# A change to a kernel

A Trainium2 kernel in Tile. Each change is traced through the code before it is run; then its result is given, and at the end why.

## The inputs

From the reference program:

~~~python
D_MODEL = 2048
BATCH = 1
SEQ = 256
DEPTH = 2
N_A_LAYERS = DEPTH // 2
N_B_LAYERS = DEPTH - N_A_LAYERS
NORM_EPS = 1e-6
RWKV_HEAD_SIZE = 64
RWKV_HEADS = D_MODEL // RWKV_HEAD_SIZE
DECAY_LORA = 96
AAA_LORA = 96
MV_LORA = 64
GN_EPS = 64e-5
NSA_HEADS = 16
NSA_GROUPS = 4
NSA_REP = NSA_HEADS // NSA_GROUPS
NSA_HEAD_DIM = D_MODEL // NSA_HEADS
NSA_WIDTH = NSA_HEADS * NSA_HEAD_DIM
KV_WIDTH = NSA_GROUPS * NSA_HEAD_DIM
N_BRANCH = 3
CMP_BLOCK = 32
CMP_STRIDE = 16
CMP_HIDDEN = 256
SEL_BLOCK = 64
SEL_TOP_N = 16
WINDOW = 512
Q_BLOCK = 64
ROPE_DIM = NSA_HEAD_DIM // 4
ROPE_THETA = 500000.0
NEG_INF = -1e30
FORCE_BONUS = 1e4
kernel_name = 'hybrid_rwkv7_nsa_yoco'
_drawn_inputs = setup_inputs
def setup_inputs(seed: int = 0) -> dict:
    key = jax.random.key(seed)
    ks = jax.random.split(key, 32)
    D = D_MODEL
    na, nb = N_A_LAYERS, N_B_LAYERS
    nv = max(na - 1, 0)
    nrm = lambda i, shape, s: jax.random.normal(ks[i], shape, jnp.float32) * s
    return {
        'x': nrm(0, (BATCH, SEQ, D), 1.0),
        'a_norm_g': 1.0 + nrm(1, (na, D), 0.02),
        'a_mu': jax.random.uniform(ks[2], (na, 6, D), jnp.float32),
        'a_w_rkvz': nrm(3, (na, 4, D, D), D ** -0.5),
        'a_w0': jax.random.uniform(ks[4], (na, D), jnp.float32, minval=-6.0, maxval=0.0),
        'a_w1': nrm(5, (na, D, DECAY_LORA), D ** -0.5),
        'a_w2': nrm(6, (na, DECAY_LORA, D), 0.1 * DECAY_LORA ** -0.5),
        'a_a0': nrm(7, (na, D), 0.1),
        'a_a1': nrm(8, (na, D, AAA_LORA), D ** -0.5),
        'a_a2': nrm(9, (na, AAA_LORA, D), 0.1 * AAA_LORA ** -0.5),
        'a_v0': nrm(10, (nv, D), 0.1),
        'a_v1': nrm(11, (nv, D, MV_LORA), D ** -0.5),
        'a_v2': nrm(12, (nv, MV_LORA, D), 0.1 * MV_LORA ** -0.5),
        'a_k_k': 0.85 + nrm(13, (na, D), 0.02),
        'a_k_a': 1.0 + nrm(14, (na, D), 0.02),
        'a_r_k': nrm(15, (na, RWKV_HEADS, RWKV_HEAD_SIZE), 0.1),
        'a_ln_g': 1.0 + nrm(16, (na, D), 0.02),
        'a_ln_b': nrm(17, (na, D), 0.02),
        'a_w_o': nrm(18, (na, D, D), D ** -0.5),
        'kv_norm_g': 1.0 + nrm(19, (D,), 0.02),
        'kv_w': nrm(20, (D, 6 * KV_WIDTH), D ** -0.5),
        'cmp_pe': nrm(21, (2, CMP_BLOCK, NSA_HEAD_DIM), 0.1),
        'cmp_w1': nrm(22, (2, CMP_BLOCK * NSA_HEAD_DIM, CMP_HIDDEN), (CMP_BLOCK * NSA_HEAD_DIM) ** -0.5),
        'cmp_w2': nrm(23, (2, CMP_HIDDEN, NSA_HEAD_DIM), CMP_HIDDEN ** -0.5),
        'b_norm_g': 1.0 + nrm(24, (nb, D), 0.02),
        'b_w_in': nrm(25, (nb, D, 2 * NSA_WIDTH + N_BRANCH * NSA_HEADS), D ** -0.5),
        'b_gate_b': nrm(26, (nb, N_BRANCH * NSA_HEADS), 0.1),
        'b_w_o': nrm(27, (nb, NSA_WIDTH, D), NSA_WIDTH ** -0.5),
        'final_g': 1.0 + nrm(28, (D,), 0.02),
    }
def setup_inputs(seed=0):
    import zlib
    import numpy as np
    out = dict(_drawn_inputs(seed))
    spreads = {}
    factors = {'a_norm_g': 2.949,
     'a_w1': 8.0,
     'a_w2': 8.0,
     'a_a0': 2.905,
     'a_a1': 3.117,
     'a_a2': 3.094,
     'a_k_k': 8.0,
     'a_k_a': 5.961,
     'a_ln_g': 6.762,
     'a_ln_b': 6.572,
     'kv_norm_g': 8.0,
     'cmp_pe': 3.892,
     'b_norm_g': 8.0,
     'b_gate_b': 8.0,
     'final_g': 2.738}
    for name, (base, spread) in spreads.items():
        noise = np.random.default_rng([zlib.crc32(name.encode()), seed]).standard_normal(out[name].shape)
        drawn = base * np.exp(spread * noise) if base else spread * noise
        out[name] = jnp.asarray(drawn.astype(out[name].dtype))
    for name, factor in factors.items():
        out[name] = (out[name] * factor).astype(out[name].dtype)
    return out
~~~

## The kernel

This version passes the check below. Parts that the changes do not touch are left out, as marked.

~~~python
import math
from contextlib import ExitStack
import numpy as np
import concourse.bass as bass
import concourse.tile as tile
from concourse import mybir
from concourse._compat import with_exitstack
F32 = mybir.dt.float32
F32R = mybir.dt.float32r
AF = mybir.ActivationFunctionType
OP = mybir.AluOpType
AX = mybir.AxisListType
PSUM = bass.MemoryType.PSUM
T, D, NK = 256, 2048, 16
LORA = 96
CH = 64
NCH = T // CH
DECAY = math.exp(-0.5)
NEG = -1e30
NCMP = 15
# ... lines 21 to 23 left out
SCALE = 128 ** -0.5
def _layout():
    p = np.arange(128)
    q = np.arange(64)
    f = {}
    f["ident"] = np.eye(128)
    f["bo"] = (p[:, None] // 64 == np.arange(2)[None])
    f["mi"] = (p % 64)[:, None] <= q[None]
    f["mst"] = (p % 64)[:, None] < q[None]
    f["rst"] = np.tile((np.arange(T) % CH != 0)[None], (128, 1))
    half_d = 16
    inv = (np.float32(500000.0) ** (-np.arange(half_d, dtype=np.float32) / np.float32(half_d))).astype(np.float32)
    pos = (np.arange(2)[None] * 128 + p[:, None]).astype(np.float32)
    ang = (pos[:, :, None] * inv[None, None]).astype(np.float32)
    f["cos"] = np.cos(ang.astype(np.float64)).reshape(128, 32)
    f["sin"] = np.sin(ang.astype(np.float64)).reshape(128, 32)
    angc = ((16.0 * (p % NCMP) + 31.0).astype(np.float32)[:, None] * inv[None]).astype(np.float32)
    f["ccos"] = np.cos(angc.astype(np.float64))
    f["csin"] = np.sin(angc.astype(np.float64))
    f["caus"] = np.where(p[None] <= p[:, None], 0.0, NEG)
    tt = np.arange(2)[None] * 128 + p[:, None]
    cend = 16 * np.arange(NCMP) + 31
    vis = cend[None, None] <= tt[:, :, None]
    f["vis"] = np.where(vis | ~vis.any(-1, keepdims=True), 0.0, NEG).reshape(128, 2 * NCMP)
    f["anyv"] = vis.any(-1)
    f["vm"] = [[(r // 64 == i) and (r % 64 // 16 in rows) for i in range(2) for rows in ((0, 2), (1,))] for r in range(128)]
    cols, parts, off = {}, [], 0
    for k, v in f.items():
        v = np.asarray(v, np.float32)
        cols[k] = (off, v.shape[1])
        parts.append(v)
        off += v.shape[1]
    return cols, np.ascontiguousarray(np.concatenate(parts, 1))
COLS, BLOB = _layout()
RAWB, AHEAD, SPLB = 5, 3, 2
HS, HSK = 300, 4
W1D, CXG = 5, 1
# ... lines 61 to 67 stand in the diff
PACES, PACE, HOLD = (0.0, 1.8, 0.9, 0.9), [0.0], [False]
FILL = (3, 4, 4, 0, 0, 5, 4, 0, 4, 0, 4, 4)
FILLO, LASTFILL = 4, 36
QZ = (0, 25, 24, 1, 2, 23, 22, 21, 3, 20, 19, 18, 4, 17, 16, 15, 14, 13, 12, 11, 10)
SQG, XPG, W2G = 0, 1, 0
ZB = 8
KS, KD = 3, 3
WARM, PRE, KM, MEN = (11, 5, 4, 4), 4, 4, "vsgp"
QTB, QB, PB, TB, OGB, RPB = 1, 8, 3, 3, 1, 1
OLG, VLG = 1, 0
TAILB = 0
AB = dict(PF=(3,4))
OTG = 0
RPG = 0
THB = 0
APOOL = 3
PRI = dict(chPE=0, chE=100, srPE=0, srE=0, skPE=0, skE=0, stE=0, atPE=1000, atE=0, cpPE=0, w=0, mx=0)
DV, DW, DK, DZ, DT, DL, DRM = 2000.0, 1000.0, 1400.0, 1200.0, 1000.0, 8000.0, 1300.0
class Sched:
    def __init__(self):
        self.t = 0.0
        self.bg = []
    def add(self, gen):
        self.bg.append([gen, self.t, None])
    def pump(self):
        for it in list(self.bg):
            if it[1] > self.t:
                continue
            if it[2] is not None and not it[2]():
                continue
            it[2] = None
            try:
                r = next(it[0])
            except StopIteration:
                self.bg.remove(it)
                continue
            if callable(r):
# ... lines 105 to 125 left out
class Weights:
# ... lines 127 to 134 left out
    def add(self, ap, per, queue=True):
# ... lines 136 to 161 left out
    def low(self, n=99):
        while self.due and n:
            n -= 1
            lv, src, hv, eng = self.due.pop(0)
            eng.tensor_tensor(lv, src, hv.bitcast(F32), op=OP.subtract)
    def ensure(self, n):
        while self.split < min(n, len(self.order)):
# ... lines 169 to 174 left out
            src = self.raw[p][0][:, u * per:(u + 1) * per, :]
# ... lines 176 to 178 left out
            eng = self.nc.gpsimd if self.split in self.on_pool else self.nc.vector
            self.nc.scalar.activation(hv, src, AF.Copy)
            self.due.append((lv, src, hv, eng))
# ... lines 182 to 189 left out
def hybrid_kernel(ctx: ExitStack, tc: tile.TileContext, a: dict, out: bass.AP):
    nc = tc.nc
    V, S, G, PE = nc.vector, nc.scalar, nc.gpsimd, nc.tensor
    sch = Sched()
# ... lines 194 to 207 left out
    dram = ctx.enter_context(tc.tile_pool(name="dram", bufs=1, space=bass.MemoryType.DRAM))
# ... lines 209 to 216 left out
            pool.tile([128, 512 if kind == "bank" else 1024], F32, name=f"{kind}{n}", bufs=1)
# ... lines 218 to 226 left out
    vd = dram.tile([NK, 128, T], F32, name="vd")
    zd = dram.tile([NK, 128, T], F32, name="zd")
    def store_heads(d, nb, tt, t, eng):
        for i in range(2):
            dst = bass.AP(tensor=d.tensor, offset=d.offset + 4 * nb * 128 * T + (2 * tt + i) * CH,
                          ap=[[T, 64], [64 * T, 8], [1, 64]])
            eng.dma_start(dst, t[64 * i:64 * i + 64, :].rearrange("p (n d) -> p n d", d=64))
# ... lines 234 to 237 left out
    def by_rows(w, k0, nk, c0, cols):
        return w[k0 * 128:(k0 + nk) * 128, c0:c0 + cols].rearrange("(k p) c -> p k c", p=128)
    def rows(w, c0, cols, queue=True):
        return [u for k in range(0, NK, 2) for u in W.add(by_rows(w, k, 2, c0, cols), 1, queue)]
    def cols128(w, c0):
        for q in range(2):
            W.add(by_rows(w, 8 * q, 8, c0, 128), 4)
# ... lines 245 to 262 left out
    OSEQ = (("L", 0, 10), ("L", 10, 12), ("R", 0, 12), (1, 0, 12), ("L", 12, 14), ("R", 12, 14), (1, 12, 14), (2, 0, 14),
            ("L", 14, 16), ("R", 14, 16), (1, 14, 16), (2, 14, 16))
    ow = {nb: rows(a["a_w_o"][0], 512 * nb, 512, False) for nb in range(1, 4)}
    for n, side in enumerate("LR"):
        ow[side] = [u for k in range(0, NK, 4) for u in W.add(by_rows(a["a_w_o"][0], k, 4, 256 * n, 256), 2, False)]
    for nb, k0, k1 in OSEQ + ((3, 0, 16),):
        W.queue(ow[nb][k0 // 2:k1 // 2] if nb in ("L", "R") else ow[nb][k0:k1])
# ... lines 270 to 272 left out
    for j in range(2):
        rows(kvw, 512 * j, 512)
        w1 = [u for q in range(8) for u in W.add(by_rows(a["cmp_w1"][j], 4 * q, 4, 0, HID), 2, False)]
        for k, u in enumerate(rows(kvw, 1024 + 1024 * j, 512, False)):
# ... lines 277 to 279 left out
    for ph in QZ:
        if ph < 10:
            c0 = 128 * QB0[ph]
            rows(win, c0, 128 * QB0[ph - 1] - c0 if ph else 2096 - c0)
# ... lines 284 to 307 left out
    def load_x(tt, c0, c1):
        nc.sync.dma_start(xt[:, tt, c0:c1], a["x"][0, tt * 128:(tt + 1) * 128, c0:c1])
# ... lines 310 to 319 left out
    ident = C("ident")
# ... lines 321 to 340 left out
    def square(tt, c0, c1, i, eng):
        sl = xt[:, tt, c0:c1]
        if eng is S:
            S.activation(sq[:, :c1 - c0], sl, AF.Square, accum_out=ss[:, tt, i:i + 1])
        else:
            V.scalar_tensor_tensor(sqv[:, :c1 - c0], sl, 1.0, sl, op0=OP.mult, op1=OP.mult, accum_out=ss[:, tt, i:i + 1])
    def rstd0(tt):
        V.tensor_reduce(rs[:, tt, 0:1], ss[:, tt, :], axis=AX.X, op=OP.add)
# ... lines 349 to 368 left out
    def split_into(src, nm, k):
        h, l = ring(nm, k)
        S.activation(h, src, AF.Copy)
        V.tensor_tensor(l, src, h.bitcast(F32), op=OP.subtract)
# ... lines 373 to 380 left out
    def turn_x(kp):
        px = accp("tp")
        for tt in range(2):
            for i in range(2):
                PE.transpose(px[:, i * 256 + tt * 128:i * 256 + tt * 128 + 128],
                             xt[:, tt, (2 * kp + i) * 128:(2 * kp + i + 1) * 128], ident)
        return px
    warm = accp("warm")[:, :128]
    pp = accp("pp")
    def keep_warm(n, src=None):
        for _ in range(n):
            PE.matmul(warm, ones, ones if src is None else src, start=True, stop=True)
    def turn_half(px, tt, kp):
        for i in range(2):
            PE.transpose(px[kp][:, i * 256 + tt * 128:i * 256 + tt * 128 + 128],
                         xt[:, tt, (2 * kp + i) * 128:(2 * kp + i + 1) * 128], ident)
    def scale(tt, c0, c1):
        sl = xt[:, tt, c0:c1]
        V.tensor_scalar(sl, sl, rs[:, tt, 1:2], None, op0=OP.mult)
    def scale_s(tt, c0, c1):
        sl = xt[:, tt, c0:c1]
        S.activation(sl, sl, AF.Copy, scale=rs[:, tt, 1:2])
    def norm_x(k, px, eng):
        S.activation(xn[:, k, 1:], px, AF.Copy, scale=G_A[:, k:k + 1])
        eng.tensor_tensor(xx[:, k, :], xn[:, k, 0:T], xn[:, k, 1:], op=OP.subtract)
    startup = ExitStack()
    startup.enter_context(tc.manual_schedule(engines={dict(v=V, s=S, g=G, p=PE)[c].engine for c in MEN}))
    if True:
# ... lines 409 to 413 left out
        PE.transpose(pp[:, 0:128], prow[:, 0, :], ident)
# ... lines 415 to 422 left out
        scale(0, 0, 256)
# ... lines 424 to 432 left out
        def norm_half(tt):
            S.activation(xn[:, 0, 1 + 128 * tt:129 + 128 * tt], turned_x[0][:, 128 * tt:128 * tt + 128], AF.Copy, scale=G_A[:, 0:1])
# ... lines 435 to 448 left out
        scale(1, 0, 256)
# ... lines 450 to 466 left out
    def prep(kp):
        if kp == 2:
            banks(tp=(6,))
        px = turned_x[kp] if kp < 2 else turn_x(kp)
        for i in range(2) if kp else ():
            k = 2 * kp + i
            sl = px[:, i * 256:i * 256 + 256]
# ... lines 474 to 476 left out
    def prep_params():
        nc.sync.dma_start(cst[:, 128:], a["blob"][:, 128:])
        for n, v in enumerate((a["a_w0"][0], a["a_a0"][0], a["a_k_a"][0],
# ... lines 480 to 482 left out
        PE.transpose(pp[:, 0:128], prow[:, 1, :], ident)
# ... lines 484 to 489 left out
    def mixgen_v():
        yield lambda: "turned" in phase_done
        for k in range(2, NK):
# ... lines 493 to 500 left out
            if k == 3:
                for tt in range(2):
                    scale(tt, 1024, 1536)
# ... lines 504 to 558 left out
    def store_v(nb, ps):
        for tt in range(2):
            t = ph0.tile([128, 512], F32, name="vst", bufs=2)
            S.activation(t, ps[tt], AF.Copy)
            store_heads(vd, nb, tt, t, nc.sync)
    def phase_v():
        ps = [two() for _ in range(3)]
        lo = accp("lora")
        for q in range(4):
# ... lines 568 to 580 left out
            for i, nm in enumerate(("w", "a")):
# ... lines 582 to 593 left out
    def phase_z(nb):
        ps = two()
        yield from rows_block(ps, "z", 512)
        for tt in range(2):
            th = kph.tile([128, 512], F32, name="zth", bufs=2)
            S.activation(th, ps[tt], AF.Tanh, scale=0.5)
            S.activation(th, th, AF.Copy, scale=0.5, bias=0.5)
# ... lines 601 to 605 left out
    late = tc.alloc_tile_pool(name="late", bufs=1, side="right")
    kph = tc.alloc_tile_pool(name="kph", bufs=1)
    SPW = 512 + NCH * (CH + 1) + 256 + 256
# ... lines 609 to 619 left out
    c3 = lambda x: x.rearrange("p (c t) -> p c t", c=NCH)
    def stage_k(j):
        PE, V, S, G = Ranked(nc.tensor, "skPE"), Ranked(nc.vector, "skE"), Ranked(nc.scalar, "skE"), Ranked(nc.gpsimd, "skE")
# ... lines 623 to 626 left out
        BK = sp[:, 0:512].rearrange("p (c x t) -> p c x t", c=NCH, x=2)
        pp = sp[:, 512:512 + NCH * (CH + 1)].rearrange("p (c t) -> p c t", c=NCH)
        kr = sp[:, SPW - 512:SPW - 256]
        at = sp[:, SPW - 256:]
# ... lines 631 to 640 left out
        S.activation(sqk, pk, AF.Square, scale=KK[:, j:j + 1])
# ... lines 642 to 649 left out
        S.activation(thw, la[:, :256], AF.Tanh, scale=0.5, bias=W0H[:, j:j + 1])
        S.activation(tha, la[:, 256:], AF.Tanh, scale=0.5, bias=A0H[:, j:j + 1])
        V.tensor_scalar(sst, rn[:, 256:260].rearrange("p (a b) -> p a b", a=2), 1e-24, None, op0=OP.max)
        G.tensor_tensor(rnt, sst, half[:, 0:4].rearrange("p (a b) -> p a b", a=2), op=OP.pow)
        S.activation(thw, thw, AF.Copy, scale=0.5, bias=0.5)
# ... lines 655 to 660 left out
        for tt in range(2):
            PE.transpose(rn[:, tt * 128:(tt + 1) * 128], rnx[:, tt * 128:(tt + 1) * 128], ident)
        sch.t += 215
        G.memset(pp[:, :, 0:1], 1.0)
        S.activation(pp[:, :, 1:], c3(cum), AF.Exp, scale=-DECAY)
        pinv = tmp("pinv")
        S.activation(pinv, cum, AF.Exp, scale=DECAY)
        an, f = tmp("an"), tmp("f")
        S.activation(an, tha, AF.Copy, scale=-0.5, bias=-0.5)
        S.activation(f, tha, AF.Identity, scale=KAH[:, j:j + 1], bias=KAM[:, j:j + 1])
        V.tensor_tensor(f, ksb, f, op=OP.mult)
# ... lines 672 to 675 left out
        V.tensor_tensor(an, nk, an, op=OP.mult)
        S.activation(kr, f, AF.Copy, scale=RK[:, j:j + 1])
# ... lines 678 to 685 left out
        for c in range(NCH):
# ... lines 687 to 694 left out
        for odd in range(2):
            for q in range(2):
# ... lines 697 to 700 left out
                src = blocks[r0:r0 + 32].rearrange("p n (e s) -> p (n e) s", e=2) if q else blocks[r0:r0 + 32, :, 0:32]
                nc.sync.dma_start(dst, src)
# ... lines 703 to 712 left out
    def stage_t(b):
        PE, V, S, G = Ranked(nc.tensor, "stE"), Ranked(nc.vector, "stE"), Ranked(nc.scalar, "stE"), Ranked(nc.gpsimd, "stE")
        yield lambda: (8 * b + 7) in a1done and (b == 0 or "scan" in phase_done)
# ... lines 716 to 719 left out
        X = late.tile([128, 1024], F32, name="invX", bufs=1)
# ... lines 721 to 735 left out
        def view(t, r0, c0, n, step, rows, colsn, tr=False):
            base = t[:, r0, c0:c0 + 1]
            ap = [list(base.ap[0]), [step * 33, n], [32, rows], [1, colsn]]
            return bass.AP(tensor=base.tensor, offset=base.offset, ap=ap)
        for lv in (2, 4):
# ... lines 741 to 743 left out
            x = X[:, :n * lv * lv].rearrange("p (n i j) -> p n i j", n=n, i=lv)
            sh = [128, n, lv, lv]
            for k in range(lv):
                colA = view(A, lv, k, n, 2 * lv, lv, 1).to_broadcast(sh)
                rowT = view(Tm, k, 0, n, 2 * lv, 1, lv).to_broadcast(sh)
# ... lines 749 to 752 left out
            for k in range(lv):
                colT = view(Tm, lv, lv + k, n, 2 * lv, lv, 1).to_broadcast(sh)
# ... lines 755 to 759 left out
            V.tensor_copy(view(Tm, lv, 0, n, 2 * lv, lv, lv), m2)
        def dot(out, aa, bb, ni, nj, kk):
            x = X[:, :ni * nj * kk].rearrange("p (i j k) -> p i j k", i=ni, j=nj)
            m = 2 if b and ni * nj * kk > 512 else 1
            for i0, i1 in [(ni * n // m, ni * (n + 1) // m) for n in range(m)]:
# ... lines 765 to 772 left out
                V.tensor_reduce(out[:, i0:i1], x[:, i0:i1], axis=AX.X, op=OP.add)
# ... lines 774 to 777 left out
        for lv in (8, 16):
# ... lines 779 to 782 left out
            for g, o in enumerate(corner):
                turn(Tt[:, g * lv:g * lv + lv], Tm[:, o:o + lv, o:o + lv].rearrange("p k j -> p j k"))
            for g, o in enumerate(corner):
# ... lines 786 to 802 left out
    R = [slice(0, 64), slice(64, 128)]
    H = lambda x, h: R[h ^ x]
    NU = NK // 2
    Yb, SPL0 = [], []
    inverse = lambda d, u, q: bass.AP(tensor=d.tensor, offset=d.offset + (q * 64 + u // 2 * 8 + u % 2) * 1024,
                                      ap=[[32, 32], [2048, NCH], [1, 32]])
    slot = lambda c: c % 2 * 2 + c // 2
    def load_a(U, which="AT"):
        sch.require(lambda: "T" not in which or U // 4 in tdone)
        for x in range(2):
            for h in range(2):
                j, at = 2 * U + x, 64 * (h ^ x) + 32
                if "A" in which:
                    d = abdd[j // 8][1]
                    src = bass.AP(tensor=d.tensor, offset=d.offset + (j % 8 * 8 + h) * 2048, ap=[[32, 32], [4096, NCH], [1, 32]])
                    G.dma_start(A10[at:at + 32, x, :, 0:32], src)
                if "T" in which:
                    G.dma_start(T00[64 * h:64 * h + 32, x, :, 0:32], inverse(tnd[U // 4], (j % 8) * 2 + h, 0))
    def load_y(U, eng=G, qs=(1, 0)):
        sch.require(lambda: U // 4 in tdone)
        for q in qs:
            for x in range(2):
                for h in range(2):
                    at = 64 * (h ^ x) + 32 * q
                    eng.dma_start(Yb[U % 2][at:at + 32, x, :, 32 * q:32 * q + 32],
                                inverse(yvd[U // 4], ((2 * U + x) % 8) * 2 + h, q))
    def phase_z3():
        nonlocal A10, T00, vt, zt
        ps = two()
        for k in range(NK):
            yield from rows_step(ps, "z", k, W.get(), 512)
            used.add(("z", k))
            if k == ZHOOK:
                sch.require(lambda: len(a1done) == 16)
                kph.release()
                early = tc.alloc_tile_pool(name="early", bufs=1, side="right", reuse_waits="tile")
                early_pool.append(early)
                one = lambda name, shape: early.tile(shape, F32, name=name)
                SPL0.extend(one(f"spl0{x}", [128, SPW + 256]) for x in range(2))
                A10 = one("a10", [128, 2, NCH, 64])
                Yb.append(one("Yb0", [128, 2, NCH, 64]))
                T00, vt, zt = [one(n, [128, 2, NCH, 64]) for n in ("t00", "vt", "zt")]
                for t in (Yb[0], A10, T00):
                    G.memset(t, 0.0)
        for tt in range(2):
            th = (vt, zt)[tt].rearrange("p x c d -> p (x c d)")
            S.activation(th, ps[tt], AF.Tanh, scale=0.5)
            S.activation(th, th, AF.Copy, scale=0.5, bias=0.5)
            V.tensor_tensor(th, ps[tt], th, op=OP.mult)
            z3.append(th)
    for j in range(16):
        sch.add(stage_k(j))
    for b in range(2):
        sch.add(stage_t(b))
    for nm, i in ZK:
        sch.run((phase_z3() if i == 3 else phase_z(i)) if nm == "z" else phase_k(i))
    phase_done.update(("z", "k"))
    sch.require(lambda: "mixed" in phase_done and len(a1done) == 16)
    ph1.release()
    scan = tc.alloc_tile_pool(name="scan", bufs=1, reuse_waits="tile")
    psum.release()
    psum = open_psum((("bank", 0), ("bank", 1), ("pair", 2), ("pair", 0), ("pair", 1)))
    banks(acc=(0, 1))
    rps = [accp() for _ in range(2)]
# ... lines 867 to 873 stand in the diff
    BKT = [[one(f"bkt{i}{x}", [128, NCH - 1, 2, 64]) for x in range(2)] for i in range(2)]
    mb = one("mb", [128, 2, T])
    ones2 = one("ones2", [128, 2])
    PCH, PBK, OU, GY, GS, AT, XS, STA, SST, NRM = [{} for _ in range(10)]
    mm = dict(stop=True, skip_group_check=True)
    each = [(x, h) for x in range(2) for h in range(2)]
    in_order = ExitStack()
    in_order.enter_context(tc.manual_schedule(engines={e.engine for e in (PE, V, S, G, nc.sync)}))
    SPLIT = (0, 256, 512, 772, 1028, SPW)
    def load_spl(U, pieces=range(10)):
        if len(pieces) == 10:
            for x in range(2):
                nc.sync.dma_start(SPL[U % 2][x][:, :SPW], spd[2 * U + x])
            return
        for i in pieces:
            x, c0, c1 = i // 5, SPLIT[i % 5], SPLIT[i % 5 + 1]
            nc.sync.dma_start(SPL[U % 2][x][:, c0:c1], spd[2 * U + x][:, c0:c1])
# ... lines 891 to 897 stand in the diff
            for i, v in enumerate((a["a_ln_g"][0], a["a_ln_b"][0])):
                src = bass.AP(tensor=v.tensor, offset=v.offset + U * 256 + x * 128 + h * 64, ap=[[0, 64], [256, nu], [1, 64]])
                nc.sync.dma_start(gb[H(x, h), i, x:2 * nu:2], src)
    def load_rows(t, d, U):
        flat = t.rearrange("p x c d -> p x (c d)")
        nc.sync.dma_start(flat[:, 0], d[2 * U])
        for h in range(2):
            nc.sync.dma_start(flat[H(1, h), 1], d[2 * U + 1, R[h]])
    def parts(U, x):
        t = SPL[U % 2][x]
        return (t[:, 0:512].rearrange("p (c x t) -> p c x t", c=NCH, x=2),
                t[:, 512:512 + NCH * (CH + 1)].rearrange("p (c t) -> p c t", c=NCH),
                t[:, SPW - 512:SPW - 256],
                t[:, SPW - 256:].rearrange("p (x c t) -> p x c t", x=2, c=NCH))
    def scale_r(U, x):
        if x == 0:
            PCH[U] = scan.tile([128, 2, NCH], F32, name="pc", bufs=3)
        BK, pp, kr, ar = parts(U, x)
        pr = rps[x][:, 0:256]
        V.tensor_tensor(ar[:, 1], c3(pr), pp[:, :, 1:], op=OP.mult)
        V.tensor_tensor(mb[:, x], pr, kr, op=OP.mult)
        G.tensor_copy(PCH[U][:, x], pp[:, :, CH])
        G.tensor_tensor(ARS[U % 2][x], ar[:, :, 1:, :],
                        pp[:, None, 0:NCH - 1, CH:CH + 1].to_broadcast([128, 2, NCH - 1, CH]), op=OP.mult)
    def prep(step, U):
        if step == "G":
            GY[U] = pair_tile(2).rearrange("p (x c) -> p x c", x=2)
            gp = GY[U][:, :, 0:128].rearrange("p x (c t) -> p x c t", c=NCH)
            for c in range(NCH):
                for x, h in each:
                    PE.matmul(gp[R[h], x, c, :], A10[H(x, h), x, c, :], Yb[U % 2][H(x, h), x, c, 32:64], start=True, **mm)
            gs = scan.tile([128, 2, NCH, 32], F32, name="gs", bufs=1)
            S.activation(gs, gp, AF.Copy)
            GS[U] = gs
            sch.t += 550
        elif step == "Y":
            yp = GY[U][:, :, 128:256].rearrange("p x (c t) -> p x c t", c=NCH)
            for c in range(NCH):
                for x, h in each:
                    PE.matmul(yp[H(x, h), x, c, :], T00[R[h], x, c, :], GS[U][R[h], x, c, :], start=True, **mm)
            for h in range(2):
                lo = slice(64 * h, 64 * h + 32)
                S.activation(Yb[U % 2][lo, :, :, 32:64], yp[lo], AF.Copy)
            sch.t += 550
        elif step[0] == "B":
            x = int(step[1])
            BK = parts(U, x)[0]
            bt = rps[0] if U else PBK[1][:, 512 * x:512 * x + 512]
            for c in range(NCH - 1):
                PE.transpose(bt[:, c * 128:c * 128 + 128], BK[:, c].rearrange("p x t -> p (x t)"), ident)
            S.activation(BKT[U % 2][x], bt[:, :384].rearrange("p (c h k) -> p c h k", c=NCH - 1, h=2), AF.Copy)
            sch.t += 300
        elif step[0] == "A":
            x = int(step[1])
            if x == 0:
                AT[U] = (pair_tile(2), rps[1])
            both, m = AT[U]
            BK, pp, kr, ar = parts(U, x)
            for c in range(NCH):
                o = x * 256 + c * 64
                for e in range(2):
                    for h in range(2):
                        k = h ^ e
                        PE.matmul(both[R[k], h * 512 + o:h * 512 + o + 64], BK[R[h], c, k, :], ar[R[h], 1, c, :], start=True, **mm)
                for h in range(2):
                    PE.matmul(m[R[h], o:o + 64], BK[R[h], c, h, :], ar[R[h], 0, c, :], start=True, **mm)
            sch.t += 900
        else:
            both, m = AT[U]
            i = int(step[1])
            out, src, mask = ((AMR[U % 2][:, i], both[:, 512 * i:512 * i + 512], "mi") if i < 2 else (AMA[U % 2], m, "mst"))
            V.tensor_tensor(out.rearrange("p x c t -> p (x c) t"), src.rearrange("p (n t) -> p n t", t=64),
                            C(mask)[:, None, :].to_broadcast([128, 2 * NCH, 64]), op=OP.mult)
    def view(U, c0, n):
        return PBK[U].rearrange("p (x c) -> p x c", x=2)[:, :, c0:c0 + n]
# ... lines 973 to 991 stand in the diff
            X = scan.tile([128, 2, 64], F32, name="X", bufs=2)
            S.activation(X, px, AF.Copy)
            XS[U] = X
            sch.t += 350
        elif p == 1:
# ... lines 997 to 1010 stand in the diff
                else:
                    V.tensor_tensor(nxt, SST[U][1], pS, op=OP.add)
                dec = None
                if c < NCH - 2:
                    dec = scan.tile([128, 2, 64], F32, name="sP", bufs=2)
                    for x in range(2):
                        S.activation(dec[:, x], nxt[:, x], AF.Copy, scale=PCH[U][:, x, c:c + 1])
                SST[U] = (nxt, dec)
            sch.t += 700
# ... lines 1020 to 1044 stand in the diff
        elif step == "v":
            (V if U == NU - 1 else G).tensor_tensor(vt[:, xs], vt[:, xs], bon[:, xs, :, None].to_broadcast([128, xs.stop - xs.start, NCH, 64]), op=OP.mult)
        elif step == "b":
            (V if U == NU - 1 else G).tensor_tensor(vt[:, xs], vt[:, xs], wide(1), op=OP.add)
        elif step == "g":
            V.tensor_tensor(O[:, xs], O[:, xs], wide(0), op=OP.mult)
        elif step == "+":
            V.tensor_tensor(O[:, xs], O[:, xs], vt[:, xs], op=OP.add)
        elif step == "z":
            V.tensor_tensor(O[:, xs], O[:, xs], zt[:, xs], op=OP.mult)
# ... lines 1055 to 1067 stand in the diff
            mixed[("y", 2 * U + x)] = (yh, yl)
        for x, (yh, yl) in enumerate(made):
            V.tensor_tensor(yl, yt[x], yh.bitcast(F32), op=OP.subtract)
        sch.t += 350
    ops = {}
    def half_step(o, k, wh, wl):
        mh, ml = need(("y", k))
        for tt in range(2):
            ts = slice(tt * 128, tt * 128 + 128)
            oo = o[:, tt * 256:tt * 256 + 256]
            kw = dict(skip_group_check=True)
            PE.matmul(oo, mh[:, ts], wh, start=k == 0 and tt == 0, stop=False, **kw)
            PE.matmul(oo, mh[:, ts], wl, start=False, stop=False, **kw)
            PE.matmul(oo, ml[:, ts], wh, start=False, stop=k == NK - 1, **kw)
            yield 3 * N256
    def o_part(nb, k0, k1):
        if nb not in ops:
            if nb in (1, 2):
                both = pair_tile(4 - 2 * nb)
                ops[nb] = [both[:, 512 * x:512 * x + 512] for x in range(2)]
            elif nb == 3:
                ops[nb] = [accp("acc") for _ in range(2)]
            else:
                ops[nb] = accp("acc")
        if nb in ("L", "R"):
            for k in range(k0, k1, 2):
                wh, wl = W.get()
                for i in range(2):
                    yield from half_step(ops[nb], k + i, wh[:, i, :], wl[:, i, :])
            if nb == "R" and 0 not in ops:
                ops[0] = [[ops[s][:, tt * 256:tt * 256 + 256] for s in "LR"] for tt in range(2)]
            return
        for k in range(k0, k1):
            yield from rows_step(ops[nb], "y", k, W.get(), 512)
    def stream():
        for j in range(NK):
            yield from cols_block("r", rps[j % 2][:, 0:256])
# ... lines 1105 to 1119 left out
    load_y(0, G, (1,))
    load_a(0, "A")
    fill(6)
    load_y(0, nc.sync, (0,))
    phase_done.add("scan")
    sch.pump()
    load_a(0, "T")
    load_v(0, G)
    fill(10)
    G.memset(ones2, 1.0)
    G.memset(Yb[1], 0.0)
    load_y(1)
    fill(8)
    load_spl(1)
    fill(8)
    PBK[1] = pair_tile(1)
    for step in PROLOGUE:
        if isinstance(step, int):
            fill(step)
        elif step[0] == "V":
            PACE[0] = 0.0
            for _ in range(int(step[1:])):
                sch.pump()
        elif step[0] == "R":
            scale_r(0, int(step[1]))
        elif step == "I":
            phase_done.add("inv")
            PACE[0] = PACES[0]
        else:
            prep(step, 0)
            if step == "Y":
                load_a(1)
    for U in range(NU):
        PBK[U] = pair_tile(U % 2)
        P = U - 1
        PACE[0] = PACES[min(U + 1, 3)]
# ... lines 1156 to 1168 stand in the diff
                if U + 1 < NU:
                    load_v(U + 1)
            if U == 0 and v == 2:
                PACE[0] = 0.0
                for _ in range(9):
                    sch.pump()
                PACE[0] = PACES[1]
            if v < 10 and U + 2 < NU:
                load_spl(U + 2, (v,))
            if v == 1 and U + 1 < NU:
                scale_r(U + 1, 0)
            if v == 6 and U + 1 < NU:
                scale_r(U + 1, 1)
            if U:
                for step in NORM.get(v, ()):
                    finish(P, step)
            for step in AUX.get(v, ()):
                if step == "T":
                    if U:
                        turn_y(P)
                elif U + 1 < NU:
                    prep(step, U + 1)
            if v == 3 and U == 0:
                for tt in range(2):
                    store_heads(zd, 3, tt, z3[tt], G)
            if v > 7 and U == 0:
                load_gb(0, 6, each[v - 8:v - 7])
            if v == 10 and U in (2, 3, 4, 5):
                load_gb(6, 2, each[U - 2:U - 1])
            if v == 5 and U + 2 < NU:
                load_a(U + 2, "AT" if U != 2 else "A")
            if v == 8 and U == 2:
                load_a(U + 2, "T")
            if v == 8:
                load_rows(vt, vd, U)
            if v == 9:
                load_rows(zt, zd, U)
            fill(FILLO if U + 1 == NU else FILLL[v] if U + 2 == NU else FILL[v])
            sch.pump()
    U = NU - 1
    fill(6)
    finish(U, "nmr")
    halves = [slice(x, x + 1) for x in range(2)]
    for x in range(2):
        finish(U, ("04", "48")[x])
        for step in "vbg+z":
            if step == "g":
                fill(4)
            finish(U, step, halves[x])
# ... lines 1218 to 1227 left out
    def open_kv():
        nonlocal bp, kvp, xlp, ssh, rsh
        scan.release()
# ... lines 1231 to 1239 left out
    def rstd(ss, rs, tt):
        V.tensor_reduce(rs[:, tt, 0:1], ss[:, tt, :], axis=AX.X, op=OP.add)
        V.tensor_scalar(rs[:, tt, 0:1], rs[:, tt, 0:1], 1.0 / D, 1e-6, op0=OP.mult, op1=OP.add)
        G.tensor_tensor(rs[:, tt, 1:2], rs[:, tt, 0:1], half[:, 0:1], op=OP.pow)
    def residual(nb, ps):
        xl = xlp.tile([128, 2, 512], F32, name="xl", bufs=3)
        nc.sync.dma_start(xl, a["x"][0][:, nb * 512:(nb + 1) * 512].rearrange("(a p) c -> p a c", p=128))
        for tt in range(2):
            pieces = ps[tt] if isinstance(ps[tt], list) else [ps[tt]]
            n = 512 // len(pieces)
            for i, piece in enumerate(pieces):
# ... lines 1251 to 1256 left out
    def turn_h(nb, xl):
        for kp in range(2):
            pt = accp("tp")
            for i in range(2):
                for tt in range(2):
                    PE.transpose(pt[:, i * 256 + tt * 128:i * 256 + tt * 128 + 128],
                                 xl[:, tt, (2 * kp + i) * 128:(2 * kp + i + 1) * 128], ident)
            sch.t += 430
            for i in range(2):
                k = nb * 4 + 2 * kp + i
                src = pt[:, i * 256:i * 256 + 256]
                for nm, gg in (("kv", KVG), ("u", BG)):
# ... lines 1269 to 1273 left out
                    S.activation(h, src, AF.Copy, scale=gg[:, k:k + 1])
                    V.scalar_tensor_tensor(l, src, gg[:, k:k + 1], h.bitcast(F32), op0=OP.mult, op1=OP.subtract)
# ... lines 1276 to 1298 left out
    def rope(t, g, cos, sin, pool, eng, bufs=2):
# ... lines 1300 to 1304 left out
        eng.tensor_tensor(w[0], x1, cb, op=OP.mult)
        eng.tensor_tensor(w[1], x2, sb, op=OP.mult)
        eng.tensor_tensor(w[2], x2, cb, op=OP.mult)
        eng.tensor_tensor(w[3], x1, sb, op=OP.mult)
        eng.tensor_tensor(x1, w[0], w[1], op=OP.subtract)
        eng.tensor_tensor(x2, w[2], w[3], op=OP.add)
# ... lines 1311 to 1316 left out
    PE.transpose(pt0[:, 0:64], perow, ident[:64, :64])
    V.tensor_copy(peT, pt0[:, 0:64])
    cmpx = {}
    def kv_k(which, t):
        rope(t, GRP, C("cos"), C("sin"), kvp, V)
        for gp in range(2):
            pt = accp("tp")
            for i in range(2):
                for tt in range(2):
                    PE.transpose(pt[:, i * 256 + tt * 128:i * 256 + tt * 128 + 128], t[:, tt, 2 * gp + i, :], ident)
            S.activation(KT[:, 2 * gp:2 * gp + 2, :, which * 128:which * 128 + 128],
                         pt.rearrange("p (g s t) -> p g s t", g=2, s=2), AF.Copy)
    def kv_c(j, t):
        CXE = G if CXG else V
        hl = [kvp.tile([128, 16, 2, GRP, NCMP], F32R, name=f"cx{v}", bufs=1) for v in range(2)]
        for gp in range(2):
            pt = accp("tp")
            for i in range(2):
                for tt in range(2):
                    PE.transpose(pt[:, i * 256 + tt * 128:i * 256 + tt * 128 + 128], t[:, tt, 2 * gp + i, :], ident)
            for v in range(2):
                tmp = kvp.tile([128, 16, 2, NCMP], F32, name="cxt", bufs=2)
                src = pt.rearrange("p (g c i) -> p i g c", g=2, i=16)[:, :, :, v:v + NCMP]
                for i in range(2):
                    V.tensor_tensor(tmp[:, :, i, :], src[:, :, i, :],
# ... lines 1342 to 1346 left out
    def phase_kv(n, j=None):
# ... lines 1348 to 1359 left out
        for tt in range(2):
            S.activation(t[:, tt].rearrange("p g d -> p (g d)"), ps[tt], AF.Copy, scale=RS[tt])
# ... lines 1362 to 1367 left out
    def compress(j, o):
        PE, V, S, G = Ranked(nc.tensor, "cpPE"), Ranked(nc.vector, "cpPE"), Ranked(nc.scalar, "cpPE"), Ranked(nc.gpsimd, "cpPE")
# ... lines 1370 to 1372 left out
        for m in range(2):
            PE.transpose(pt[:, m * 128:m * 128 + 120], t[:, m * 128:(m + 1) * 128], ident[:120, :120])
# ... lines 1375 to 1380 left out
        S.activation(th, hs, AF.Tanh, scale=0.5)
        V.tensor_scalar(th, th, 0.5, 0.5, op0=OP.mult, op1=OP.add)
        V.tensor_tensor(hs, hs, th, op=OP.mult)
        yield 0.0
        o2 = accp("tp")
        if j == 0:
# ... lines 1387 to 1394 left out
            PE.transpose(o3[:, :60], kc[:60, 0, 0, :], ident[:60, :60])
# ... lines 1396 to 1418 left out
    at = tc.alloc_tile_pool(name="attn", bufs=1)
# ... lines 1420 to 1427 left out
    for tt in range(2):
        rb = at.tile([128, 128], F32, name="rb", bufs=1)
        V.tensor_copy(rb, RS[tt].to_broadcast([128, 128]))
        PE.transpose(pr[:, tt * 128:(tt + 1) * 128], rb, ident)
# ... lines 1432 to 1436 left out
    def phase_q(n):
# ... lines 1438 to 1444 left out
        for tt in range(2):
            S.activation(t[:, tt], ps[tt][:, :128 * nh].rearrange("p (g d) -> p g d", g=nh), AF.Copy, scale=rsq[:, tt:tt + 1])
            if n == 0:
                gl = at.tile([128, 48], F32, name="gl", bufs=2)
                V.scalar_tensor_tensor(gl, ps[tt][:, 128 * nh:nc_], RS[tt], gbias, op0=OP.mult, op1=OP.add)
                S.activation(gl, gl, AF.Tanh, scale=0.5)
# ... lines 1451 to 1456 left out
        for g in range(nh)[::-1]:
            pt = accp("PT")[:, :T]
            for tt in range(2):
                PE.transpose(pt[:, tt * 128:tt * 128 + 128], t[:, tt, g, :], ident)
# ... lines 1461 to 1465 left out
    def phase_z(h):
# ... lines 1467 to 1480 left out
        V.tensor_tensor(z, z, RST, op=OP.mult)
        S.activation(th, z, AF.Tanh, scale=0.5)
        V.scalar_tensor_tensor(z, th, 1.0, z, op0=OP.add, op1=OP.mult)
# ... lines 1484 to 1493 left out
    def weigh(h):
        PE, V, S, G = Ranked(nc.tensor, "atPE"), Ranked(nc.vector, "atE"), Ranked(nc.scalar, "atE"), Ranked(nc.gpsimd, "atE")
# ... lines 1496 to 1501 left out
        parts = list(enumerate(((qh, kh), (qh, kl), (ql, kh))))
# ... lines 1503 to 1517 left out
        V.tensor_tensor(vA, vA, cb, op=OP.add)
        V.tensor_tensor(vc, vc, C("vis").rearrange("p (x c) -> p x c", x=2), op=OP.add)
        V.tensor_reduce(mx[:, 0, 0:2], vA, axis=AX.X, op=OP.max, negate=True)
        V.tensor_reduce(mx[:, :, 2], vc, axis=AX.X, op=OP.max, negate=True)
        V.tensor_tensor(vD, vD, cb, op=OP.add)
# ... lines 1523 to 1527 left out
        c0 = 64 * (h % 2)
        Pc = pcs[:, :, c0 + 32:c0 + 32 + NCMP].bitcast(F32)
        for x in range(2):
            S.activation(P0[:, x], vA[:, x], AF.Exp, bias=mx[:, 0, x:x + 1], accum_out=sm[:, 0, x:x + 1])
        for t in range(2):
            S.activation(Pc[:, t], vc[:, t], AF.Exp, bias=mx[:, t, 2:3], accum_out=sm[:, t, 2:3])
        for x in range(2):
            S.activation(P1[:, x].rearrange("p (s t) -> p s t", s=2), vB[:, x], AF.Exp,
                         bias=mx[:, 1, x:x + 1], accum_out=sm[:, 1, x:x + 1])
# ... lines 1537 to 1544 left out
        S.activation(pcs[:, :, c0:c0 + 32].rearrange("p t (d c) -> p t d c", d=2)[:, :, :, 0:NCMP],
                     Pc[:, :, None, :].to_broadcast([128, 2, 2, NCMP]), AF.Copy)
        V.tensor_tensor(pcs[:, :, c0 + 32:c0 + 32 + NCMP], Pc, pcs[:, :, c0:c0 + NCMP].bitcast(F32), op=OP.subtract)
        yield 600.0
        return P0, P1, pcs
    def attend(p):
        PE, V, S, G = Ranked(nc.tensor, "atPE"), Ranked(nc.vector, "atE"), Ranked(nc.scalar, "atE"), Ranked(nc.gpsimd, "atE")
# ... lines 1552 to 1558 left out
        def turned(pieces, exact=False):
            pt = accp("PT")
            for i, piece in enumerate(pieces):
                PE.transpose(pt[:, i * 128:(i + 1) * 128], piece, ident)
# ... lines 1563 to 1640 left out
    def accumulate(tt, ps, c0, cols, i):
        hv = h2[:, tt, c0:c0 + cols]
        V.tensor_tensor(hv, ps, hv, op=OP.add)
        scr = fin.tile([128, 512], F32, name="scr", bufs=2)
        S.activation(scr[:, :cols], hv, AF.Square, scale=D ** -0.5, accum_out=ssf[:, tt, i:i + 1])
        (G if i < 4 else V).tensor_tensor(hv if i < 3 else h3[:, tt, c0 - 1536:c0 - 1536 + cols], hv, fg[:, c0:c0 + cols], op=OP.mult)
    def finish(tt):
        V.tensor_reduce(rsh[:, tt, 0:1], ssf[:, tt, :], axis=AX.X, op=OP.add)
        G.tensor_tensor(rsh[:, tt, 1:2], rsh[:, tt, 0:1], half[:, 0:1], op=OP.pow)
        for i, (c0, c1) in enumerate(((0, 256), (256, 512), (512, 1024), (1536, 2048), (1024, 1536))):
            hv = h2[:, tt, c0:c1] if i != 3 else h3[:, tt, :]
            if i in (1, 3):
                S.activation(hv, hv, AF.Copy, scale=RS[tt])
            else:
                V.tensor_scalar(hv, hv, RS[tt], None, op0=OP.mult)
            (nc.scalar if i == 3 else nc.sync).dma_start(out[0, tt * 128:(tt + 1) * 128, c0:c1], hv)
    def phase_bo():
# ... lines 1658 to 1674 left out
        for tt in range(2):
# ... lines 1676 to 1685 left out
            finish(tt)
# ... lines 1687 to 1709 left out
~~~

## The check

Each version is built for the chip and then run in the instruction-level simulator with its race detector on. The run must end, and the outputs must be finite and agree with the reference within bounds. A version can fail by a data race, a semaphore race, a deadlock, NaN or inf, wrong values, a read of memory that it has not written, or a refusal by the build. The simulator fills memory that was never written with NaN and refuses most reads of bytes that still belong to an earlier tile. Tile gives a tile its slot at its first write; tiles of one tag take their slots in the order in which the code first writes them, while other ready work may be reordered; a deadlock over slots is found when the kernel is built. The race detector takes semaphore waits and drains, with what follows from them, as order. Queue order serves between TensorE's matmuls and transposes, except in the row-tile case below; on another engine it does not order a compute instruction's write after an earlier compute instruction's read, whatever the distance. It also counts as data races, when nothing orders them, two engines on one PSUM bank and 32-partition quadrant, reads included; two matmuls from different row tiles of one tiling mode into one bank and quadrant; and two Pool instructions in which different Q7 cores both read or both write the same 16 partitions, the cores being counted from each operand's start partition. A wait on an engine's compute instruction covers its earlier compute instructions. Most reads of SBUF or PSUM bytes last written under another tensor's name are refused, padding included.

## Change 1, to the kernel above

~~~diff
--- before.py
+++ after.py
@@ -61,7 +61,7 @@
 KPO = 3
 KLAG = 2
 AUX = {2: ("B0",), 3: ("G",), 4: ("B1", "Y"), 7: ("A0",), 9: ("A1",), 10: ("T", "M2"), 11: ("M0", "M1")}
-NORM = {1: ("nmr", "02"), 4: ("v", "b", "24"), 5: ("46",), 6: ("68",), 7: ("g",), 8: ("+", "z")}
+NORM = {0: ("s0", "s1"), 1: ("s2", "s3"), 2: ("rg",), 4: ("nmr", "02", "24", "v"), 5: ("46", "b"), 6: ("68",), 7: ("g",), 8: ("+", "z")}
 FILLL = (3, 4, 4, 0, 0, 5, 4, 0, 4, 0, 4, 4)
 PROLOGUE = ("R0", "R1", 6, "G", "B0", 4, "I", "Y", "B1", 2, "A0", 2, "A1", "M2", "M0", "M1", "V5", 2)
 ZHOOK = 9
@@ -867,7 +867,7 @@
     one = lambda name, shape: scan.tile(shape, F32, name=name)
     SPL = [SPL0, [one(f"spl1{x}", [128, SPW + 256]) for x in range(2)]]
     Yb.append(one("Yb1", [128, 2, NCH, 64]))
-    UV = [one(f"uv{i}", [128, 2, NCH, 2, 64]) for i in range(2)]
+    UV = [one(f"uv{i}", [128, 2, 2, NCH, 64]) for i in range(2)]
     AMA = [one(f"ama{i}", [128, 2, NCH, 64]) for i in range(2)]
     AMR = [one(f"amr{i}", [128, 2, 2, NCH, 64]) for i in range(2)]
     ARS = [[one(f"ars{i}{x}", [128, 2, NCH - 1, 64]) for x in range(2)] for i in range(2)]
@@ -891,7 +891,7 @@
     def load_v(U, eng=nc.sync):
         for x in range(2):
             for h in range(2):
-                eng.dma_start(UV[U % 2][R[h], 1 - x, :, h, :], vd[2 * U + x, R[h], :].rearrange("p (c d) -> p c d", c=NCH))
+                eng.dma_start(UV[U % 2][R[h], 1 - x, h], vd[2 * U + x, R[h], :].rearrange("p (c d) -> p c d", c=NCH))
     gb = one("gb", [128, 2, 12, 64])
     def load_gb(U, nu, part):
         for x, h in part:
@@ -973,19 +973,19 @@
     def removal(U, c):
         uv, px = UV[U % 2], view(U, 0, 64)
         for x, h in each:
-            PE.matmul(px[H(x, h), x], AMA[U % 2][R[h], x, c, :], uv[R[h], 1 - x, c, h, :], start=True, **mm)
+            PE.matmul(px[H(x, h), x], AMA[U % 2][R[h], x, c, :], uv[R[h], 1 - x, h, c, :], start=True, **mm)
     def phase(U, c, p):
         uv, px, pu, pS = UV[U % 2], view(U, 0, 64), view(U, 64, 64), view(U, 128, 64)
         O = view(U, 192 + 64 * c, 64)
         st = SST[U][0] if c else None
         if p == 0:
-            removal(U, c)
             if c == 0:
                 for i in range(NCH):
                     for x, h in each:
                         o = x * 512 + 448 + 2 * i
-                        PE.matmul(PBK[U][H(x, h), o:o + 2], mb[R[h], x, 64 * i:64 * i + 64], ones2[R[h]], start=False, **mm)
-            else:
+                        PE.matmul(PBK[U][H(x, h), o:o + 2], mb[R[h], x, 64 * i:64 * i + 64], ones2[R[h]], start=True, **mm)
+            removal(U, c)
+            if c:
                 for k, o in enumerate((px, O)):
                     for x, h in each:
                         PE.matmul(o[H(x, h), x], ARS[U % 2][x][R[h], k, c - 1, :], st[R[h], x, :], start=False, **mm)
@@ -997,14 +997,14 @@
             for x, h in each:
                 PE.matmul(pu[R[1 - h], 1 - x], Yb[U % 2][H(x, h), x, slot(c), :], XS[U][H(x, h), x, :], start=False, **mm)
             for h in range(2):
-                S.activation(uv[R[1 - h], :, c, h, :], pu[R[1 - h]], AF.Copy)
+                S.activation(uv[R[1 - h], :, h, c, :], pu[R[1 - h]], AF.Copy)
             sch.t += 200
         else:
             for x, h in each:
-                PE.matmul(O[H(x, h), x], AMR[U % 2][:, h, x, c, :], uv[:, 1 - x, c, h, :], start=False, **mm)
+                PE.matmul(O[H(x, h), x], AMR[U % 2][:, h, x, c, :], uv[:, 1 - x, h, c, :], start=False, **mm)
             if c < NCH - 1:
                 for x, h in each:
-                    PE.matmul(pS[R[h], x], BKT[U % 2][x][:, c, h, :], uv[:, 1 - x, c, h, :], start=False, **mm)
+                    PE.matmul(pS[R[h], x], BKT[U % 2][x][:, c, h, :], uv[:, 1 - x, h, c, :], start=False, **mm)
                 nxt = scan.tile([128, 2, 64], F32, name="S", bufs=3)
                 if c == 0:
                     V.tensor_copy(nxt, pS)
@@ -1020,25 +1020,34 @@
     def stats(U, c):
         if c == 0:
             STA[U] = (scan.tile([128, 2, 4, 6], F32, name="sta", bufs=2), scan.tile([128, 2, 4, 2], F32, name="mv", bufs=2))
-        sta = STA[U][0]
+        src = view(U, 192 + 64 * c, 64) if U == NU - 1 else OU[U][:, :, 64 * c:64 * c + 64]
         for x in range(2):
-            V.bn_stats(sta[:, x, c, :], view(U, 192 + 64 * c, 64)[:, x])
+            V.bn_stats(STA[U][0][:, x, c, :], src[:, x])
     def finish(U, step, xs=slice(0, 2)):
+        if step == "copy":
+            OU[U] = scan.tile([128, 2, 264], F32, name="O", bufs=1)
+            whole = PBK[U].rearrange("p (x c) -> p x c", x=2)[:, :, 192:456]
+            if U == NU - 1:
+                S.activation(OU[U][:, :, 256:264], whole[:, :, 256:264], AF.Copy)
+            else:
+                S.activation(OU[U], whole, AF.Copy)
+            return
+        if step[0] == "s":
+            stats(U, int(step[1]))
+            return
         sta, mv = STA[U]
         if step == "rg":
             rg = scan.tile([128, 2, 4], F32, name="rg", bufs=2)
-            NRM[U] = (rg, scan.tile([128, 2, 4], F32, name="nmr", bufs=2), scan.tile([128, 2, 4], F32, name="bon", bufs=2))
-            OU[U] = scan.tile([128, 2, NCH, 64], F32, name="O", bufs=1)
+            NRM[U] = (rg, scan.tile([128, 2, 4], F32, name="nmr", bufs=2))
             V.tensor_tensor(mv, sta[:, :, :, 1:3], sta[:, :, :, 4:6], op=OP.add)
             V.tensor_tensor(rg, sta[:, :, :, 1], sta[:, :, :, 4], op=OP.subtract)
             V.scalar_tensor_tensor(rg, rg, 16.0, rg, op0=OP.mult, op1=OP.mult)
             V.tensor_tensor(rg, rg, mv[:, :, :, 1], op=OP.add)
             V.tensor_scalar(rg, rg, 1.0 / 64.0, 64e-5, op0=OP.mult, op1=OP.add)
             G.tensor_tensor(rg, rg, half[:, 0:8].rearrange("p (a b) -> p a b", a=2), op=OP.pow)
-            S.activation(NRM[U][2], view(U, 448, 8)[:, :, 0:8:2], AF.Copy)
             return
-        rg, nmr, bon = NRM[U]
-        O = OU[U]
+        rg, nmr = NRM[U]
+        O, bon = OU[U][:, :, 0:256].rearrange("p x (c d) -> p x c d", c=NCH), OU[U][:, :, 256:264:2]
         wide = lambda i: gb[:, i, 2 * (U % 6) + xs.start:2 * (U % 6) + xs.stop, None, :].to_broadcast([128, xs.stop - xs.start, NCH, 64])
         if step == "nmr":
             V.scalar_tensor_tensor(nmr, mv[:, :, :, 0], -0.5, rg, op0=OP.mult, op1=OP.mult)
@@ -1055,13 +1064,13 @@
         else:
             for n in range(int(step[0]), int(step[1])):
                 x, i = n // 4, n % 4
-                S.activation(O[:, x, i, :], view(U, 192 + 64 * i, 64)[:, x], AF.Identity, scale=rg[:, x, i:i + 1], bias=nmr[:, x, i:i + 1])
+                S.activation(O[:, x, i, :], view(U, 192 + 64 * i, 64)[:, x] if U == NU - 1 else O[:, x, i, :], AF.Identity, scale=rg[:, x, i:i + 1], bias=nmr[:, x, i:i + 1])
     def turn_y(U):
         yt = [PBK[U][:, x * 512:x * 512 + 256] for x in range(2)]
         for i in range(NCH):
             for x, h in each:
                 r = H(x, h)
-                PE.matmul(yt[x][R[h], i * 64:i * 64 + 64], OU[U][r, x, i, :], ident[r, r], start=True, **mm)
+                PE.matmul(yt[x][R[h], i * 64:i * 64 + 64], OU[U][r, x, 64 * i:64 * i + 64], ident[r, r], start=True, **mm)
         made = [ring("y", 2 * U + x) for x in range(2)]
         for x, (yh, yl) in enumerate(made):
             S.activation(yh, yt[x], AF.Copy)
@@ -1156,13 +1165,15 @@
         for v in range(12):
             HOLD[0] = U > 0 and v in (0, 1, 2, 11)
             phase(U, v // 3, v % 3)
-            if v % 3 == 2:
+            if v % 3 == 2 and U == NU - 1:
                 stats(U, v // 3)
             sch.pump()
             if v == 10 and U + 2 < NU:
                 load_y(U + 2, qs=(1,))
             if v == 11:
-                finish(U, "rg")
+                finish(U, "copy")
+                if U == NU - 1:
+                    finish(U, "rg")
             if v == 0:
                 if U and U + 1 < NU:
                     load_y(U + 1, qs=(0,))
~~~

### Trace

1. Hunks in order.
 - NORM: adds s0–s3 and "rg" at v=0..2; moves "nmr", "02", "24", "v" to v=4 and "b" to v=5.
 - UV: `[128,2,NCH,2,64]` becomes `[128,2,2,NCH,64]`, same bytes.
 - `load_v`, `removal` and `phase`: indices follow; the mb/ones2 matmuls move before `removal` and get `start=True`.
 - `stats`: reads OU except for the last U.
 - `finish`: new "copy" and "s*" steps; O is `[128,2,264]`; the bon tile is dropped.
 - "02".."68": in place on O except for the last U.
 - `turn_y`: flat index.
 - Main loop: stats in the loop only for U=7; "copy" at v=11, "rg" there only for U=7.

2. UV indices. The load writes `UV[U % 2][R[h], 1 - x, h]`, shape [64,4,64], from `"p (c d) -> p c d"`, also [64,4,64]. `removal` reads `uv[R[h], 1 - x, h, c, :]`, the same rows and block. Phase 1 writes `uv[R[1 - h], :, h, c, :]` as [64,2,64] from `pu[R[1 - h]]`, also [64,2,64]. Phase 2 reads `uv[:, 1 - x, h, c, :]`: rows R[h] come from the DMA and rows R[1-h] from the activation. Every printed site uses (x, h, c, d), so no unwritten row is read.

3. Does `start=True` on the bonus matmuls wipe something? For U, c=0, each writes `PBK[U][H(x, h), o:o + 2]`, o = x*512+448+2i, in bank x. The Trainium skill's PSUM page states that a first_mm matmul clears bits, not data, over the bank and the written quadrants. So i=1 clears the bits of i=0's columns 448–449 and leaves their sums. Each sum is one matmul, so nothing needs accumulating. `removal` then starts with `start=True`, clears the bits again and sets columns 0–63. Afterwards pu (64–127), pS (128–191) and O (192–447) meet clear bits and overwrite first. No later write in the unit reaches 448–455 before the copy.

4. Chunk c=1 (middle) and c=3 (last): `removal` starts again; ARS k=0 adds onto px because its bits are set; k=1 overwrites O(c); AMR then adds. Data of O(0..c-1) stays. The order at c>0 is unaltered by the diff, since `if c:` replaces the `else`.

5. Row tiles. Bonus and removal both contract over R[h] into H(x,h) of bank x, so quadrant half q has row half q^x. The pu matmul contracts H(x,h) into R[1-h] of bank 1-x: with b=1-x and q=1-h its row half is h^x = q^b, the same mapping. `turn_y`, the previous user of the pair slot, contracts H(x,h) into R[h] of bank x: again q^x. The moved matmuls bring no second row tile into any bank and quadrant.

6. Is mb ready and kept for the bonus matmuls, now first on PE? `scale_r(U+1, 0)` and `scale_r(U+1, 1)` run at v=1 and v=6 of U, after U's bonus at v=0 and before U+1's. U=0 gets R0 and R1 in PROLOGUE. Tile draws the read and write dependencies on mb.

7. The copy. `whole` is columns 192:456 of each 512-column half, 264 columns. O fills 192–447 over c=0..3; bonus fills 448–455, i=0..3, two columns each because ones2 has two. H(x,0) and H(x,1) cover 128 partitions in both banks. Every element read has been written. At v=11 `phase(U, 3, 2)` precedes it in the code, and the copy depends on those matmuls. ScalarE may read PSUM and write fp32 to SBUF.

8. Slot of "O", bufs=1. OU[U] is now first written at v=11 of U instead of during U+1. Does OU[U-1] still have readers? Its last is `turn_y(P)`, issued from AUX at v=10, one trip earlier. The scalar copy thus waits on PE work already issued, and that PE work waits on "z" at v=8. For U=0 the slot is empty; for U=7 the first write is the 256:264 activation, after turn_y(6) at v=10. No cycle arises on the in-order engines.

9. Steps for P in trip U. v=0: "s0" makes STA[P], `bn_stats` on OU columns 0–63, then "s1"; v=1: "s2", "s3" finish all four; v=2: "rg" reads sta and makes NRM[P]; v=4: "nmr", then "02". All eight (x,i) pieces are done by v=6 ("68"), "g" at 7, "+" and "z" at 8, `turn_y` at 10. Nothing is used before its write in code order. The in-place activation writes O after the V reads; rg depends on those reads, and Tile adds the write-after-read.

10. sta, bufs=2, in U=7: STA[6] at v=0, STA[7] at v=2; STA[5] was last used for P=5 in U=6. NRM has two tags of two bufs: rg[6] at v=2, rg[7] at v=11, with rg[6] last read at v=6. Both fit.

11. bon is now `OU[U][:, :, 256:264:2]`, shape [128,2,4], the even columns the old copy took. With `None` it broadcasts as before. Columns 256–263 do not overlap the in-place writes to 0–255. vt: "b" moves to v=5, still before "+" at 8 and before `load_rows(vt, vd, U)`, which follows NORM in trip 8. gb entries for P=0 arrive in U=0, v=8..11, before "b" of U=1.

12. The last unit. `stats(7, c)` reads PSUM through `view`; "copy" fills only 256:264; "04" and "48" read PSUM and write O; then "v b g + z". `turn_y` reads `OU[U][r, x, 64 * i:64 * i + 64]`, [64,64], all written. The vector statistics and the scalar bonus copy touch the same banks, and Tile serializes same-bank pairs of two engines within a tensor. Lines 1218–1227 are left out, so the tail's call is not judged.

13. Space: O grows by 2*8*4 = 64 bytes per partition; the removed bon was two slots of 32 bytes, 64 in all. The sum is unchanged.

14. Weighing: no printed line yields a fault. The riskiest access is the copy of columns 192:456 into the single "O" slot; it is closed by `10: ("T", "M2")`, which issues the old tile's last reader before v=11, and by the bonus loop that fills 448–455. The second is the new `start=True`, closed by `removal` clearing the bits directly afterwards while data stays. The forecast is a pass.

Verdict before the run: it passes the check (chance of passing: 90 in 100).

### Result

The version passed the check.

## Why change 1 passed

A near version failed with a data race:

~~~text
PsumBankConflict: PSUM bank conflict (core 0): PE WRITE(pair0_5093) and the earlier PE WRITE(pair0_5093) both use PSUM bank 5, partitions 64-95, and nothing orders them: the earlier instruction is PE instruction #2147 and engine PE is only synchronized with PE instructions through #2076. PSUM collision: two Tensor Engine matmuls from different row tiles (stationary operands at SBUF partitions 64 and 0, tiling mode 64x64) write the same PSUM bank quadrant (partitions 64-127 and 64-127) without ordering. The PE array runs different row tiles of one tiling mode concurrently; on trn2 this is NRT error 1004 (PSUM_COLLISION) at 4 or more fp32 columns per matmul and silently wrong sums at 1-2 colum [cut]
~~~

From that version to this one (the hunks that bear on the fault; 8 others are left out):

~~~diff
--- before.py
+++ after.py
@@ -969,34 +969,26 @@
             V.tensor_tensor(out.rearrange("p x c t -> p (x c) t"), src.rearrange("p (n t) -> p n t", t=64),
                             C(mask)[:, None, :].to_broadcast([128, 2 * NCH, 64]), op=OP.mult)
-    def view_o(U, c):
-        return PBK[U][:, 0:512].rearrange("p (x c) -> p x c", x=2)[:, :, 64 * c:64 * c + 64]
     def view(U, c0, n):
-        return PBK[U][:, 512:896].rearrange("p (x c) -> p x c", x=2)[:, :, c0:c0 + n]
-    def sums(U):
-        for i in range(NCH):
-            for x, h in each:
-                o = 896 + 8 * x + 2 * i
-                PE.matmul(PBK[U][H(x, h), o:o + 2], mb[R[h], x, 64 * i:64 * i + 64], ones2[R[h]], start=True, **mm)
-        sch.t += 300
+        return PBK[U].rearrange("p (x c) -> p x c", x=2)[:, :, c0:c0 + n]
     def removal(U, c):
         uv, px = UV[U % 2], view(U, 0, 64)
         for x, h in each:
-            PE.matmul(px[H(x, h), x], AMA[U % 2][R[h], x, c, :], uv[R[h], 1 - x, h, c, :], start=x == 0, **mm)
+            PE.matmul(px[H(x, h), x], AMA[U % 2][R[h], x, c, :], uv[R[h], 1 - x, h, c, :], start=True, **mm)
     def phase(U, c, p):
         uv, px, pu, pS = UV[U % 2], view(U, 0, 64), view(U, 64, 64), view(U, 128, 64)
-        O = view_o(U, c)
+        O = view(U, 192 + 64 * c, 64)
         st = SST[U][0] if c else None
         if p == 0:
             if c == 0:
-                sums(U)
+                for i in range(NCH):
+                    for x, h in each:
+                        o = x * 512 + 448 + 2 * i
+                        PE.matmul(PBK[U][H(x, h), o:o + 2], mb[R[h], x, 64 * i:64 * i + 64], ones2[R[h]], start=True, **mm)
             removal(U, c)
             if c:
-                for x, h in each:
-                    PE.matmul(px[H(x, h), x], ARS[U % 2][x][R[h], 0, c - 1, :], st[R[h], x, :], start=False, **mm)
+                for k, o in enumerate((px, O)):
+                    for x, h in each:
+                        PE.matmul(o[H(x, h), x], ARS[U % 2][x][R[h], k, c - 1, :], st[R[h], x, :], start=False, **mm)
             X = scan.tile([128, 2, 64], F32, name="X", bufs=2)
-            S.activation(X, px, AF.Copy)
-            if c:
-                for x, h in each:
-                    PE.matmul(O[H(x, h), x], ARS[U % 2][x][R[h], 1, c - 1, :], st[R[h], x, :], start=x == 0, **mm)
             S.activation(X, px, AF.Copy)
             XS[U] = X
~~~

The easiest break is two row tiles in one PSUM bank and quadrant. Printed `H = lambda x, h: R[h ^ x]` sends row half h to partition half h^x. In the passing version `PBK[U].rearrange("p (x c) -> p x c", x=2)` gives x=0 and x=1 separate 512-column banks, so the 64-row matmuls bring each bank and quadrant one row half only; the AMR and BKT matmuls contract over all 128 rows. The bonus matmuls keep to it with `o = x * 512 + 448 + 2 * i`.

The near version put both x in one bank: px, pu and pS in `PBK[U][:, 512:896]`, the sums at `896 + 8 * x + 2 * i`. There x=0, h=1 reads rows 64-127 and writes partitions 64-127; x=1, h=0 reads rows 0-63 and writes the same partitions. The message reports just that: stationary operands at 64 and 0, both writing 64-127 of bank 5, which by the printed pool order is likely the second half of `pair0`. It names no lines; `sums`, issued first, is the likely pair, and `removal` has the same form. The deciding rule is in the message and on the PSUM page of the Trainium skill: different row tiles of one tiling mode may not write one bank and quadrant at once, and TensorE queue order does not serve there.

On a chip. No chip run of this version is shown, and a pass in the simulator leaves that open.

The trace in hindsight. The forecast was right. Step 5 decided it: bonus and removal both give row half q^x in bank x, and pu and `turn_y` recount to the same mapping. One detail of step 1 is false: "24" and "v" were already at v=4 before the change, so only "nmr" and "02" move there and the order within v=4 changes; nothing rested on it. The recounts hold: O grows from 2048 to 2112 bytes, offset by two 32-byte bon slots, and the bonus fills 448-455. The result settles, for the simulator, the moved `start=True` bonus, the single "O" slot and the in-place normalisation. Step 12 left the tail's call in left-out lines unjudged and did not rest on it.

To carry over. When a change moves accumulators among PSUM columns, recompute for each bank and 32-partition quadrant which stationary row tiles write it; where matmuls of one tiling mode have as output half the row half XOR an index, keep each bank and quadrant to one row half, as a separate bank for each value of x does here, unless a wait or an explicit drain orders them.
